# Rotation of split weight buffers in the MLP's Strassen GEMMs, placement of the down projection's Strassen step, and delays of the interleaved transposes

A Trainium2 kernel in Tile, reviewed for correctness before it was run.

## The reference

~~~python
import jax, jax.numpy as jnp
from jax import lax
import numpy as np
import math
D_MODEL = 2048
BATCH = 1
SEQ = 256
DEPTH = 1
N_META = 16
HEAD_DIM = 64
RWKV_HEADS = 16
RWKV_WIDTH = RWKV_HEADS * HEAD_DIM
FOX_HEADS = 16
FOX_WIDTH = FOX_HEADS * HEAD_DIM
DECAY_LORA = 96
AAA_LORA = 96
GATE_LORA = 256
D_FF = -(-8 * D_MODEL // (3 * 256)) * 256
Q_BLOCK = 128
RMS_EPS = 1e-6
GN_EPS = 64e-5
ATTN_SCALE = HEAD_DIM ** -0.5
RWKV_SPLITS = (RWKV_WIDTH, 2 * RWKV_WIDTH, 3 * RWKV_WIDTH,
               3 * RWKV_WIDTH + DECAY_LORA, 3 * RWKV_WIDTH + DECAY_LORA + AAA_LORA)
RWKV_COLS = 3 * RWKV_WIDTH + DECAY_LORA + AAA_LORA + GATE_LORA
FOX_SPLITS = (FOX_WIDTH, 2 * FOX_WIDTH, 3 * FOX_WIDTH)
FOX_COLS = 3 * FOX_WIDTH + FOX_HEADS
N_IN = RWKV_COLS + FOX_COLS + 2 * D_MODEL
F32 = jnp.float32
def _rms(x, g):
    xf = x.astype(F32)
    xf = xf * lax.rsqrt(jnp.mean(xf * xf, axis=-1, keepdims=True) + RMS_EPS)
    return xf.astype(x.dtype) * g
def _wkv7_scan(r, w, k, v, a, b):
    B, L, H, N = r.shape
    def step(S, inp):
        r_t, w_t, k_t, v_t, a_t, b_t = inp
        sa = jnp.einsum('bhvk,bhk->bhv', S, a_t)
        S = (S * w_t[:, :, None, :] + sa[..., None] * b_t[:, :, None, :]
             + v_t[..., None] * k_t[:, :, None, :])
        return S, jnp.einsum('bhvk,bhk->bhv', S, r_t)
    xs = tuple(jnp.swapaxes(t, 0, 1) for t in (r, w, k, v, a, b))
    _, y = lax.scan(step, jnp.zeros((B, H, N, N), F32), xs)
    return jnp.swapaxes(y, 0, 1)
def _rwkv7(z, w0, w2, a0, a2, g2, k_k, k_a, r_k, gn_w, gn_b):
    B, L, _ = z.shape
    r, k, v, wd, ad, gd = jnp.split(z, RWKV_SPLITS, axis=-1)
    w_log = -jax.nn.softplus(-(w0 + jnp.tanh(wd) @ w2).astype(F32)) - 0.5
    decay = jnp.exp(-jnp.exp(w_log))
    a = jax.nn.sigmoid((a0 + ad @ a2).astype(F32))
    g = jax.nn.sigmoid(gd) @ g2
    heads = lambda t: t.reshape(B, L, RWKV_HEADS, HEAD_DIM)
    kk = heads((k * k_k).astype(F32))
    kk = kk / jnp.maximum(jnp.sqrt(jnp.sum(kk * kk, axis=-1, keepdims=True)), 1e-12)
    kf = k.astype(F32) * (1.0 + (a - 1.0) * k_a.astype(F32))
    rh, kh, vh, ah, dh = heads(r.astype(F32)), heads(kf), heads(v.astype(F32)), heads(a), heads(decay)
    y = _wkv7_scan(rh, dh, kh, vh, -kk, kk * ah)
    mu = jnp.mean(y, axis=-1, keepdims=True)
    var = jnp.mean(jnp.square(y - mu), axis=-1, keepdims=True)
    y = (y - mu) * lax.rsqrt(var + GN_EPS)
    y = y * gn_w.astype(F32).reshape(RWKV_HEADS, HEAD_DIM) + gn_b.astype(F32).reshape(RWKV_HEADS, HEAD_DIM)
    y = y + jnp.sum(rh * kh * r_k.astype(F32), axis=-1, keepdims=True) * vh
    return y.reshape(B, L, RWKV_WIDTH).astype(z.dtype) * g
def _fox(z, q_g, k_g, f_bias):
    B, L, _ = z.shape
    q, k, v, fl = jnp.split(z, FOX_SPLITS, axis=-1)
    q = _rms(q.reshape(B, L, FOX_HEADS, HEAD_DIM), q_g)
    k = _rms(k.reshape(B, L, FOX_HEADS, HEAD_DIM), k_g)
    v = v.reshape(B, L, FOX_HEADS, HEAD_DIM)
    log_f = jax.nn.log_sigmoid(fl.astype(F32) + f_bias.astype(F32))
    c = jnp.swapaxes(jnp.cumsum(log_f, axis=1), 1, 2)
    bounds = [(0, N_META)] + [(s, min(s + Q_BLOCK, L)) for s in range(N_META, L, Q_BLOCK)]
    outs = []
    for s, e in bounds:
        sc = jnp.einsum('bqhd,bkhd->bhqk', q[:, s:e], k[:, :e]).astype(F32) * ATTN_SCALE
        sc = sc + c[:, :, s:e, None] - c[:, :, None, :e]
        causal = jnp.arange(s, e)[:, None] >= jnp.arange(e)[None, :]
        p = jax.nn.softmax(jnp.where(causal, sc, -jnp.inf), axis=-1)
        outs.append(jnp.einsum('bhqk,bkhd->bqhd', p.astype(v.dtype), v[:, :e]))
    return jnp.concatenate(outs, axis=1).reshape(B, L, FOX_WIDTH)
def _layer(h, n1, w_in, mu, w0, w2, a0, a2, g2, k_k, k_a, r_k, gn_w, gn_b,
           q_g, k_g, f_bias, w_a, w_b, w_o, n2, w_gu, w_dn):
    xn = _rms(h, n1)
    proj = xn @ w_in
    z_rwkv, z_fox, z_gate = jnp.split(proj, (RWKV_COLS, RWKV_COLS + FOX_COLS), axis=-1)
    z_prev = jnp.pad(z_rwkv, ((0, 0), (1, 0), (0, 0)))[:, :-1]
    z_rwkv = z_rwkv + (z_prev - z_rwkv) * mu
    y_a = _rwkv7(z_rwkv, w0, w2, a0, a2, g2, k_k, k_a, r_k, gn_w, gn_b)
    y_b = _fox(z_fox, q_g, k_g, f_bias)
    gates = jax.nn.sigmoid(z_gate.astype(F32)).astype(h.dtype)
    g_a, g_b = jnp.split(gates, 2, axis=-1)
    merged = g_a * (y_a @ w_a) + g_b * (y_b @ w_b)
    h = h + merged @ w_o
    gate, up = jnp.split(_rms(h, n2) @ w_gu, 2, axis=-1)
    return h + (jax.nn.silu(gate) * up) @ w_dn
def first_inputs(seed: int = 0) -> dict:
    key = jax.random.key(seed)
    ks = jax.random.split(key, 24)
    nrm = lambda k, shape, scale: jax.random.normal(k, shape, F32) * scale
    Dp = DEPTH
    return {
        'x': nrm(ks[0], (BATCH, SEQ, D_MODEL), 1.0),
        'meta_tokens': nrm(ks[1], (N_META, D_MODEL), 1.0),
        'norm1_g': 1.0 + nrm(ks[2], (Dp, D_MODEL), 0.05),
        'w_in': nrm(ks[3], (Dp, D_MODEL, N_IN), D_MODEL ** -0.5),
        'rwkv_mu': jax.random.uniform(ks[4], (Dp, RWKV_COLS), F32, 0.0, 1.0),
        'rwkv_w0': jax.random.uniform(ks[5], (Dp, RWKV_WIDTH), F32, -5.0, -1.0),
        'rwkv_w2': nrm(ks[6], (Dp, DECAY_LORA, RWKV_WIDTH), 0.5 * DECAY_LORA ** -0.5),
        'rwkv_a0': nrm(ks[7], (Dp, RWKV_WIDTH), 0.1),
        'rwkv_a2': nrm(ks[8], (Dp, AAA_LORA, RWKV_WIDTH), 0.5 * AAA_LORA ** -0.5),
        'rwkv_g2': nrm(ks[9], (Dp, GATE_LORA, RWKV_WIDTH), GATE_LORA ** -0.5),
        'rwkv_k_k': 0.85 + nrm(ks[10], (Dp, RWKV_WIDTH), 0.05),
        'rwkv_k_a': 1.0 + nrm(ks[11], (Dp, RWKV_WIDTH), 0.05),
        'rwkv_r_k': nrm(ks[12], (Dp, RWKV_HEADS, HEAD_DIM), 0.1),
        'rwkv_gn_w': 1.0 + nrm(ks[13], (Dp, RWKV_WIDTH), 0.05),
        'rwkv_gn_b': nrm(ks[14], (Dp, RWKV_WIDTH), 0.01),
        'fox_q_norm_g': 1.0 + nrm(ks[15], (Dp, HEAD_DIM), 0.05),
        'fox_k_norm_g': 1.0 + nrm(ks[16], (Dp, HEAD_DIM), 0.05),
        'fox_f_bias': jax.random.uniform(ks[17], (Dp, FOX_HEADS), F32, 1.0, 4.0),
        'w_branch_a': nrm(ks[18], (Dp, RWKV_WIDTH, D_MODEL), RWKV_WIDTH ** -0.5),
        'w_branch_b': nrm(ks[19], (Dp, FOX_WIDTH, D_MODEL), FOX_WIDTH ** -0.5),
        'w_o': nrm(ks[20], (Dp, D_MODEL, D_MODEL), D_MODEL ** -0.5),
        'norm2_g': 1.0 + nrm(ks[21], (Dp, D_MODEL), 0.05),
        'w_gate_up': nrm(ks[22], (Dp, D_MODEL, 2 * D_FF), D_MODEL ** -0.5),
        'w_down': nrm(ks[23], (Dp, D_FF, D_MODEL), D_FF ** -0.5),
    }
def first_block(x, meta_tokens, norm1_g, w_in, rwkv_mu, rwkv_w0, rwkv_w2, rwkv_a0, rwkv_a2,
              rwkv_g2, rwkv_k_k, rwkv_k_a, rwkv_r_k, rwkv_gn_w, rwkv_gn_b, fox_q_norm_g,
              fox_k_norm_g, fox_f_bias, w_branch_a, w_branch_b, w_o, norm2_g, w_gate_up, w_down):
    B = x.shape[0]
    meta = jnp.broadcast_to(meta_tokens.astype(x.dtype)[None], (B, N_META, D_MODEL))
    h = jnp.concatenate([meta, x], axis=1)
    for l in range(DEPTH):
        h = _layer(h, norm1_g[l], w_in[l], rwkv_mu[l], rwkv_w0[l], rwkv_w2[l], rwkv_a0[l],
                   rwkv_a2[l], rwkv_g2[l], rwkv_k_k[l], rwkv_k_a[l], rwkv_r_k[l], rwkv_gn_w[l],
                   rwkv_gn_b[l], fox_q_norm_g[l], fox_k_norm_g[l], fox_f_bias[l], w_branch_a[l],
                   w_branch_b[l], w_o[l], norm2_g[l], w_gate_up[l], w_down[l])
    return h[:, N_META:]
CHUNK = 64
EPS = 1e-6
SB_HEADS = 8
SB_HEAD_DIM = 128
SB_WIDTH = SB_HEADS * SB_HEAD_DIM
MLA_HEADS = 8
MLA_NOPE_DIM = 128
MLA_ROPE_DIM = 64
MLA_QK_DIM = MLA_NOPE_DIM + MLA_ROPE_DIM
MLA_V_DIM = 128
MLA_WIDTH = MLA_HEADS * MLA_V_DIM
Q_LORA_RANK = 512
KV_LORA_RANK = 256
ROPE_THETA = 10000.0
D_MIX = SB_WIDTH + MLA_WIDTH
IN_SPLITS = (SB_WIDTH, SB_WIDTH, SB_WIDTH, SB_WIDTH,
             Q_LORA_RANK, KV_LORA_RANK, MLA_ROPE_DIM, MLA_WIDTH)
D_IN = sum(IN_SPLITS)
def rms_norm(x, w):
    xf = x.astype(jnp.float32)
    y = xf * lax.rsqrt(jnp.mean(xf * xf, axis=-1, keepdims=True) + EPS)
    return (y * w.astype(jnp.float32)).astype(x.dtype)
def rope_tables(positions):
    inv_freq = ROPE_THETA ** (-jnp.arange(0, MLA_ROPE_DIM, 2, dtype=jnp.float32) / MLA_ROPE_DIM)
    ang = positions.astype(jnp.float32)[..., None] * inv_freq
    return jnp.cos(ang), jnp.sin(ang)
def apply_rope(x, cos, sin):
    x1, x2 = jnp.split(x.astype(jnp.float32), 2, axis=-1)
    out = jnp.concatenate([x1 * cos - x2 * sin, x2 * cos + x1 * sin], axis=-1)
    return out.astype(x.dtype)
def to_heads(t, n_heads):
    b, s, _ = t.shape
    return t.reshape(b, s, n_heads, -1).transpose(0, 2, 1, 3)
def from_heads(t):
    b, h, s, d = t.shape
    return t.transpose(0, 2, 1, 3).reshape(b, s, h * d)
def stick_breaking_attention(q, k, v):
    seq, d = q.shape[2], q.shape[3]
    scale = 1.0 / math.sqrt(d)
    outs = []
    for b0 in range(0, seq, Q_BLOCK):
        kl = b0 + Q_BLOCK
        z = jnp.einsum('bhqd,bhkd->bhqk', q[:, :, b0:kl], k[:, :, :kl]).astype(jnp.float32) * scale
        t_idx = b0 + jnp.arange(Q_BLOCK)[:, None]
        s_idx = jnp.arange(kl)[None, :]
        before = s_idx < t_idx
        log_keep = jnp.where(before, jax.nn.log_sigmoid(-z), 0.0)
        later = lax.cumsum(log_keep, axis=3, reverse=True) - log_keep
        a = jnp.where(before, jnp.exp(jax.nn.log_sigmoid(z) + later), 0.0)
        outs.append(jnp.einsum('bhqk,bhkd->bhqd', a.astype(v.dtype), v[:, :, :kl]))
    return jnp.concatenate(outs, axis=2)
def chunk_causal_softmax_attention(q, k, v):
    seq, d = q.shape[2], q.shape[3]
    scale = 1.0 / math.sqrt(d)
    outs = []
    for b0 in range(0, seq, Q_BLOCK):
        kl = b0 + Q_BLOCK
        s_ = jnp.einsum('bhqd,bhkd->bhqk', q[:, :, b0:kl], k[:, :, :kl]).astype(jnp.float32) * scale
        t_chunk = (b0 + jnp.arange(Q_BLOCK))[:, None] // CHUNK
        s_chunk = jnp.arange(kl)[None, :] // CHUNK
        s_ = jnp.where(s_chunk <= t_chunk, s_, -jnp.inf)
        p = jax.nn.softmax(s_, axis=-1)
        outs.append(jnp.einsum('bhqk,bhkd->bhqd', p.astype(v.dtype), v[:, :, :kl]))
    return jnp.concatenate(outs, axis=2)
def hybrid_layer(x, cos, sin, pre_norm_w, w_in, q_norm_w, w_q_up, kv_norm_w, w_kv_up, w_out, post_norm_w):
    b, s, _ = x.shape
    h = rms_norm(x, pre_norm_w)
    proj = h @ w_in
    split_pts = tuple(int(i) for i in np.cumsum(IN_SPLITS)[:-1])
    sb_q, sb_k, sb_v, sb_gate, c_q, c_kv, k_rope, mla_gate = jnp.split(proj, split_pts, axis=-1)
    o_a = from_heads(stick_breaking_attention(to_heads(sb_q, SB_HEADS),
                                              to_heads(sb_k, SB_HEADS),
                                              to_heads(sb_v, SB_HEADS)))
    q_full = (rms_norm(c_q, q_norm_w) @ w_q_up).reshape(b, s, MLA_HEADS, MLA_QK_DIM)
    q_nope, q_rot = jnp.split(q_full, [MLA_NOPE_DIM], axis=-1)
    q_rot = apply_rope(q_rot, cos[:, :, None, :], sin[:, :, None, :])
    kv = (rms_norm(c_kv, kv_norm_w) @ w_kv_up).reshape(b, s, MLA_HEADS, MLA_NOPE_DIM + MLA_V_DIM)
    k_nope, v_mla = jnp.split(kv, [MLA_NOPE_DIM], axis=-1)
    k_rot = apply_rope(k_rope, cos, sin)
    k_rot = jnp.broadcast_to(k_rot[:, :, None, :], (b, s, MLA_HEADS, MLA_ROPE_DIM))
    q_mla = jnp.concatenate([q_nope, q_rot], axis=-1).transpose(0, 2, 1, 3)
    k_mla = jnp.concatenate([k_nope, k_rot], axis=-1).transpose(0, 2, 1, 3)
    o_b = from_heads(chunk_causal_softmax_attention(q_mla, k_mla, v_mla.transpose(0, 2, 1, 3)))
    mixed = jnp.concatenate([o_a * jax.nn.silu(sb_gate), o_b * jax.nn.silu(mla_gate)], axis=-1)
    y = mixed @ w_out
    return x + rms_norm(y, post_norm_w)
def second_inputs(seed: int = 0) -> dict:
    key = jax.random.key(seed)
    ks = jax.random.split(key, 12)
    f32 = jnp.float32
    x = jax.random.normal(ks[0], (BATCH, SEQ, D_MODEL), f32)
    positions = jnp.broadcast_to(jnp.arange(SEQ, dtype=jnp.int32)[None, :], (BATCH, SEQ))
    pre_norm_w = 1.0 + 0.05 * jax.random.normal(ks[1], (DEPTH, D_MODEL), f32)
    w_in = jax.random.normal(ks[2], (DEPTH, D_MODEL, D_IN), f32) * D_MODEL ** -0.5
    q_norm_w = 1.0 + 0.05 * jax.random.normal(ks[3], (DEPTH, Q_LORA_RANK), f32)
    w_q_up = jax.random.normal(ks[4], (DEPTH, Q_LORA_RANK, MLA_HEADS * MLA_QK_DIM), f32) * Q_LORA_RANK ** -0.5
    kv_norm_w = 1.0 + 0.05 * jax.random.normal(ks[5], (DEPTH, KV_LORA_RANK), f32)
    w_kv_up = jax.random.normal(ks[6], (DEPTH, KV_LORA_RANK, MLA_HEADS * (MLA_NOPE_DIM + MLA_V_DIM)), f32) * KV_LORA_RANK ** -0.5
    w_out = jax.random.normal(ks[7], (DEPTH, D_MIX, D_MODEL), f32) * D_MIX ** -0.5
    post_norm_w = 1.0 + 0.05 * jax.random.normal(ks[8], (DEPTH, D_MODEL), f32)
    return {'x': x, 'positions': positions, 'pre_norm_w': pre_norm_w, 'w_in': w_in,
            'q_norm_w': q_norm_w, 'w_q_up': w_q_up, 'kv_norm_w': kv_norm_w, 'w_kv_up': w_kv_up,
            'w_out': w_out, 'post_norm_w': post_norm_w}
def second_block(x, positions, pre_norm_w, w_in, q_norm_w, w_q_up, kv_norm_w, w_kv_up, w_out, post_norm_w):
    cos, sin = rope_tables(positions)
    for i in range(DEPTH):
        x = hybrid_layer(x, cos, sin, pre_norm_w[i], w_in[i], q_norm_w[i], w_q_up[i],
                         kv_norm_w[i], w_kv_up[i], w_out[i], post_norm_w[i])
    return x
def setup_inputs(seed=0):
    out = dict(first_inputs(seed))
    for name, value in second_inputs(seed + 1).items():
        if name != "x":
            out[name + "_2"] = value
    return out
def reference(
    x, meta_tokens, norm1_g, w_in, rwkv_mu, rwkv_w0, rwkv_w2, rwkv_a0, rwkv_a2, rwkv_g2,
    rwkv_k_k, rwkv_k_a, rwkv_r_k, rwkv_gn_w, rwkv_gn_b, fox_q_norm_g, fox_k_norm_g, fox_f_bias,
    w_branch_a, w_branch_b, w_o, norm2_g, w_gate_up, w_down, positions_2, pre_norm_w_2, w_in_2,
    q_norm_w_2, w_q_up_2, kv_norm_w_2, w_kv_up_2, w_out_2, post_norm_w_2,
):
    x = first_block(
        x, meta_tokens, norm1_g, w_in, rwkv_mu, rwkv_w0, rwkv_w2, rwkv_a0, rwkv_a2, rwkv_g2,
        rwkv_k_k, rwkv_k_a, rwkv_r_k, rwkv_gn_w, rwkv_gn_b, fox_q_norm_g, fox_k_norm_g,
        fox_f_bias, w_branch_a, w_branch_b, w_o, norm2_g, w_gate_up, w_down,
    )
    return second_block(
        x, positions_2, pre_norm_w_2, w_in_2, q_norm_w_2, w_q_up_2, kv_norm_w_2, w_kv_up_2,
        w_out_2, post_norm_w_2,
    )
_drawn_inputs = setup_inputs
def setup_inputs(seed=0):
    import zlib
    import numpy as np
    out = dict(_drawn_inputs(seed))
    spreads = {}
    factors = {'rwkv_w2': 5.021,
     'rwkv_a0': 3.316,
     'rwkv_k_k': 4.471,
     'rwkv_k_a': 2.691,
     'rwkv_gn_w': 2.726,
     'rwkv_gn_b': 8.0,
     'fox_q_norm_g': 6.286,
     'fox_k_norm_g': 4.678,
     'q_norm_w_2': 7.92,
     'kv_norm_w_2': 5.388}
    for name, (base, spread) in spreads.items():
        noise = np.random.default_rng([zlib.crc32(name.encode()), seed]).standard_normal(out[name].shape)
        drawn = base * np.exp(spread * noise) if base else spread * noise
        out[name] = __import__('jax').numpy.asarray(drawn.astype(out[name].dtype))
    for name, factor in factors.items():
        out[name] = (out[name] * factor).astype(out[name].dtype)
    return out
~~~

## The kernel before

This version passed the check below.

Parts that the change does not touch are left out, as marked.

~~~python
from contextlib import ExitStack
import numpy as np
import concourse.bass as bass
import concourse.tile as tile
from concourse import mybir
F32 = mybir.dt.float32
F32R = mybir.dt.float32r
I32 = mybir.dt.int32
AF = mybir.ActivationFunctionType
ALU = mybir.AluOpType
AX = mybir.AxisListType
D = 2048
SEQ = 256
META = 16
L = SEQ + META
LP = 288
DFF = 5632
HD = 64
KAPPA = float(np.exp(-0.5))
AHEAD = 300
GATES = ((), (4,), (5,), (6, 7, 0, 1, 2, 3))
BANKS = {"g": 4, "q": 2, "f": 2}
NEG = -1.0e30
BIG = 3.0e38
_VEC = {}
# ... lines 26 to 34 left out
NVEC = _vec_layout()
MAGIC = 12582912.0
# ... lines 37 to 45 left out
TWO_PI = _two_pi_parts()
def _constants():
# ... lines 48 to 55 left out
    c["mmask"] = np.tile(pm < np.arange(32)[None, :], (1, 2)).astype(f)
# ... lines 57 to 85 left out
def prep(i):
    a = {}
    A = np.ascontiguousarray
# ... lines 89 to 102 left out
    parts = {
# ... lines 104 to 106 left out
        "qg": np.tile(np.asarray(i["fox_q_norm_g"])[0], 2)[:, None],
        "kg": np.tile(np.asarray(i["fox_k_norm_g"])[0], 2)[:, None],
# ... lines 109 to 124 left out
    def wA(w, kpc):
        K, N = w.shape
        kt = K // 128
        return A(w.reshape(kt // kpc, kpc, 128, N // 128, 128).transpose(3, 0, 2, 1, 4))
    def wB(w, n=512):
        K, N = w.shape
# ... lines 131 to 147 left out
    a["w_gu"] = wB(np.asarray(i["w_gate_up"])[0])
    a["w_dn"] = wB(np.asarray(i["w_down"])[0])
    w = np.asarray(i["w_in_2"])[0]
    a["w2_qk"] = wA(w[:, :2048], 8)
# ... lines 152 to 166 left out
def body(tc, a, out):
    nc = tc.nc
    V, S, P, G = nc.vector, nc.scalar, nc.tensor, nc.gpsimd
    QD = nc.sync
    PSUM = bass.MemoryType.PSUM
    with ExitStack() as top:
        pool = lambda name, bufs=1, **k: top.enter_context(tc.tile_pool(name=name, bufs=bufs, **k))
# ... lines 174 to 177 left out
        dp = top.enter_context(tc.tile_pool(name="dp", bufs=1, space=bass.MemoryType.DRAM))
        def T(p, shape, tag, dt=F32, bufs=None):
            k = {} if bufs is None else {"bufs": bufs}
            return p.tile(list(shape), dt, tag=tag, name=tag, **k)
        def bank(tag="q"):
            return pg.tile([128, 512], F32, tag=tag, name=tag, bufs=BANKS[tag])
        def split(src, hi, lo):
            S.copy(hi, src)
            V.tensor_tensor(out=lo, in0=src, in1=hi.bitcast(F32), op=ALU.subtract)
        more_raw, latest = [], [None]
        def wload(src, n, m, ahead=AHEAD, dst=None, parts=1, between=None):
            f = n * m
            flip = len(more_raw) == 2 and more_raw[1]
            if len(more_raw) == 2:
                more_raw[1] = not flip
            raw = T(more_raw[0], [128, 1024], "raw2", bufs=3) if flip else T(wp, [128, 1024], "raw", bufs=3)
            hi, lo = dst or (T(wp, [128, 1024], k, F32R, bufs=3) for k in ("hi", "lo"))
            r3 = lambda t: t[:, :f].rearrange("p (n m) -> p n m", m=m)
            with tc.high_priority(offset=ahead):
                for i in range(parts):
                    ns, fs = slice(i * n // parts, (i + 1) * n // parts), slice(i * f // parts, (i + 1) * f // parts)
                    latest[0] = nc.sync.dma_start(r3(raw)[:, ns], src[:, ns])
                    if between and i == 0:
                        between()
                    split(raw[:, fs], hi[:, fs], lo[:, fs])
            return r3(hi), r3(lo)
        now, tasks = [0.0], []
        def pump():
            while True:
                due = [k_ for k_ in tasks if k_[0] <= now[0]]
                if not due:
                    return
                k_ = min(due, key=lambda k_: k_[0])
                try:
                    k_[0] = now[0] + next(k_[1])
                except StopIteration:
                    tasks.remove(k_)
        def spawn(task):
            tasks.append([now[0], task])
            pump()
        def mm(o, l, r, start=True, stop=True, **k):
            P.matmul(o, l, r, start=start, stop=stop, **k)
            now[0] += (12 + int(np.prod(r.shape[1:])) * (1 if r.dtype == F32R else 4) / 2.4) / 1e3
        def tr(o, i, eye):
            P.transpose(o, i, eye)
            now[0] += 0.11
        def mm3(o, l, r, start, stop):
            mm(o, l[0], r[0], start, False)
            mm(o, l[0], r[1], False, False)
            mm(o, l[1], r[0], False, stop)
        def gemm_a(chunks, kpc, x, m, n):
            ps = bank("g")
            nk = len(chunks) * kpc
            for ci, src in enumerate(chunks):
                w = wload(src, kpc, m)
                for j in range(kpc):
                    kt = ci * kpc + j
                    mm3(ps[:m, :n], [t[:, j] for t in w], x(kt), kt == 0, kt == nk - 1)
                    pump()
            return ps[:m, :n]
        def gemm_b(chunks, x, n=512, kt0=0):
            ps = [bank("g") for _ in range(2)]
            nk = 2 * len(chunks)
            for ci, src in enumerate(chunks):
                w = wload(src, 2, n)
                for j in range(2):
                    kt = 2 * ci + j
                    xx = x(kt0 + kt)
                    for t in range(2):
                        sl = slice(128 * t, 128 * t + 128)
                        mm3(ps[t][:, :n], [v[:, sl] for v in xx], [v[:, j] for v in w], kt == 0, kt == nk - 1)
                        pump()
            return [p[:, :n] for p in ps]
        ch = lambda w, g, c0, c1: [w[g, c] for c in range(c0, c1)]
        turn_ = [0, -1]
        def raw_w(src):
            turn_[0] ^= 1
            raw = T(wp, [128, 1024], "raw", bufs=3) if turn_[0] else T(more_raw[0], [128, 1024], "raw2", bufs=3)
            latest[0] = nc.sync.dma_start(raw.rearrange("p (n m) -> p n m", m=512), src)
            return raw
        def halves_w(raw, p, extra):
            i = turn_[1] = (turn_[1] + 1) % 5
            if i % 2 == 0:
                hi, lo = (T(wp, [128, 1024], k, F32R, bufs=3) for k in ("hi", "lo"))
            else:
                hi, lo = extra[:, i - 1], extra[:, i]
            split(raw, hi, lo)
            return tuple(t.rearrange("p (n m) -> p n m", m=512) for t in (hi, lo))
        def sums_x(xs, c, h, p, dst):
            af = T(p, [128, 2, 2, 256], "T", bufs=3)
            for k in range(2):
                hi, lo = xs(c + k * h)
                G.tensor_tensor(out=af[:, k], in0=hi.bitcast(F32), in1=lo.bitcast(F32), op=ALU.add)
            blk = lambda t, k: af[:, k, :, 128 * t:128 * t + 128]
            sf = T(p, [128, 4, 2, 128], "T", bufs=3)
            G.tensor_tensor(out=sf[:, 0], in0=blk(1, 0), in1=blk(1, 1), op=ALU.add)
            G.tensor_tensor(out=sf[:, 1], in0=sf[:, 0], in1=blk(0, 0), op=ALU.subtract)
            G.tensor_tensor(out=sf[:, 2], in0=blk(0, 0), in1=blk(1, 0), op=ALU.subtract)
            G.tensor_tensor(out=sf[:, 3], in0=blk(0, 1), in1=sf[:, 1], op=ALU.subtract)
            split(sf, dst[0], dst[1])
        def gemm_s(c1, c2, xs, sx, p, extra, e0, e1):
            h = len(c1) // 2
            m1, m6, m7, m5 = (bank("g") for _ in range(4))
            m2, m3, m4, m8 = bank("q"), bank("q"), bank("f"), bank("f")
            used = set()
            def prod(ps, l, r, j, stop=False):
                mm3(ps, [v[:, j] for v in l], [v[:, j] for v in r], id(ps) not in used, stop and j == 1)
                used.add(id(ps))
                pump()
            blk = lambda t, c: [v[:, :, 128 * t:128 * t + 128] for v in xs(c)]
            last = max(sx)
            for c in range(h):
                end = c == h - 1
                if c in sx:
                    with tc.high_priority(offset=AHEAD):
                        b12, b11, b22, b21 = (raw_w(v) for v in (c2[c], c1[c], c2[c + h], c1[c + h]))
                        t1, t2, t4 = (T(p, [128, 1024], "T", bufs=3) for _ in range(3))
                        V.tensor_tensor(out=t1, in0=b12, in1=b11, op=ALU.subtract)
                        V.tensor_tensor(out=b12, in0=b22, in1=b12, op=ALU.subtract)
                        V.tensor_tensor(out=t2, in0=b22, in1=t1, op=ALU.subtract)
                        V.tensor_tensor(out=t4, in0=b21, in1=t2, op=ALU.subtract)
                    s_ = [[v[:, k] for v in sx[c]] for k in range(4)]
                    stop = c == last
                    for ps, l, r, st in (
                        (m1, blk(0, c), b11, stop), (m2, blk(0, c + h), b21, False), (m3, s_[3], b22, False),
                        (m5, s_[0], t1, stop), (m7, s_[2], b12, stop), (m6, s_[1], t2, stop), (m4, blk(1, c + h), t4, False),
                    ):
                        with tc.high_priority(offset=AHEAD):
                            r = halves_w(r, p, extra)
                        for j in range(2):
                            prod(ps, l, r, j, st)
                    if stop:
                        S.copy(e0[:, 0], m1)
                        V.tensor_tensor(out=e0[:, 1], in0=m6, in1=e0[:, 0], op=ALU.add)
                        V.tensor_tensor(out=e1[:, 0], in0=m5, in1=e0[:, 1], op=ALU.add)
                        V.tensor_tensor(out=e0[:, 1], in0=m7, in1=e0[:, 1], op=ALU.add)
                        V.tensor_tensor(out=e1[:, 1], in0=m5, in1=e0[:, 1], op=ALU.add)
                    continue
                for src, k, ps in ((c1[c], c, (m2, m4)), (c1[c + h], c + h, (m2, m4)), (c2[c], c, (m3, m8)), (c2[c + h], c + h, (m3, m8))):
                    with tc.high_priority(offset=AHEAD):
                        r = halves_w(raw_w(src), p, extra)
                    for j in range(2):
                        for t in range(2):
                            prod(ps[t], blk(t, k), r, j, end and k >= h)
                    if end and k >= h:
                        e_ = e0 if ps[0] is m2 else e1
                        for t in range(2):
                            V.tensor_tensor(out=e_[:, t], in0=ps[t], in1=e_[:, t], op=ALU.add)
        vec = T(cp, [128, NVEC], "vec")
        nc.sync.dma_start(vec, a["vecs"])
        vc = lambda name, j=0, p=slice(None): vec[p, _VEC[name][0] + j:_VEC[name][0] + j + 1]
        vs = lambda name: vec[:, _VEC[name][0]:sum(_VEC[name])]
        epst = T(cp, [128, 4], "eps")
        V.memset(epst[:, 0:1], 1e-6)
        V.memset(epst[:, 1:2], 64e-5)
        e6, egn = epst[:, 0:1], epst[:, 1:2]
        warm = T(cp, [128, 1], "warm")
        S.activation(warm, e6, AF.Copy)
        ident = T(cp, [128, 128], "ident")
        ones = T(cp, [128, 128], "ones")
        xh = T(xp, [128, 16, L], "X0", F32R)
        xl = T(xp, [128, 16, L], "X1", F32R)
        with ExitStack() as ph:
            x3 = ph.enter_context(tc.tile_pool(name="x3", bufs=1))
            rp = ph.enter_context(tc.tile_pool(name="rp", bufs=1))
            ph.enter_context(tc.manual_schedule(engines={mybir.EngineType.PE}))
            NTMP, RT0 = 7, META - 2
            def tmp():
                return T(rp, [128, 2, L], "t", bufs=NTMP)
            def tmpf(shape):
                return T(rp, shape, "c", bufs=4)
            def tmpo():
                return T(rp, [128, 2, L], "f", bufs=4)
            cst = T(rp, [128, NC1], "cst")
            C = lambda n: cst[:, COFF[n][0]:sum(COFF[n])]
            x4 = lambda: T(rp, [128, 4 * LP], "x4", bufs=4)
            wz = tmpf([128, 512])
            V.memset(wz, 0.0)
            ps = bank()
            for _ in range(3):
                mm(ps, wz[:, :128], wz)
            FIRST = ((0, 112, 0), (112, 96, 0), (208, 128, RT0))
            pf = [bank("g") for _ in FIRST]
            xs_ = []
            def squares(xr):
                S.activation(xr, xr, AF.Square)
# ... lines 364 to 389 left out
            def norm():
                yield 1.5
                ps = bank()
                for j in range(3):
                    mm(ps[:, :L], ones, xs_[j][:, 0], j == 0, False)
                for i in range(4):
                    mm(ps[:, :L], ones, xs_[3][:, i], False, i == 3)
                S.activation(rs, ps[:, :L], AF.Sqrt, bias=e6, scale=1.0 / D)
                V.reciprocal(rs, rs)
# ... lines 399 to 403 left out
                V.tensor_scalar(out=rsn[:, 2:4], in0=rsn[:, 0:2], scalar1=0.5, scalar2=None, op0=ALU.mult)
            spawn(norm())
            rks = T(rp, [128, 8, 2], "rks")
            G.dma_start(rks, a["rks"])
# ... lines 408 to 434 left out
            tw = T(rp, [96, 2, L], "tw", F32R)
            th = tmp()
            S.activation(th[:96, 0], lz[:96], AF.Tanh)
            split(th[:96, 0], tw[:, 0], tw[:, 1])
            fr = slice(96, 112)
            fx = tmp()
# ... lines 441 to 451 left out
            def gate_by_token():
# ... lines 453 to 456 left out
                V.tensor_copy(cq, ps[:, :32].rearrange("p (a b) -> p a b", b=16))
            spawn(gate_by_token())
            lz = T(rp, [128, L], "lz", bufs=2)
            shift(pf[1][:96, :L], 96, 1, lz[:96])
# ... lines 461 to 463 left out
            for j in range(2):
                lz = T(rp, [128, L], "lz", bufs=2)
                shift((pf[2][:, :L - RT0], gd1)[j], 128, 2 + j, lz[:, META:], RT0)
                th = tmp()
                half_tanh(th[:, 0, :SEQ], lz[:, META:], 0.0)
                split(th[:, 0, :SEQ], sg[:, 0, j], sg[:, 1, j])
            ydr = [T(dp, [4, 128, 512], "ydr%d" % k_) for k_ in range(2)]
            def to_units(src, dst, tag):
                ps = bank(tag)
                for j in range(2):
                    for t in range(2):
                        tr(ps[:, 256 * j + 128 * t:256 * j + 128 * t + 128], src[:, t, 128 * j:128 * j + 128], ident)
                ys = tmpf([128, 512])
                S.copy(ys, ps)
# ... lines 478 to 495 left out
            def rwkv(q, kz, rz, vz):
# ... lines 497 to 499 left out
                for dst, sl, tx, hb in ((sgm, 0, tw, 0), (av, 1, ta, 8)):
                    for j in range(2):
                        ps = bank("f")
                        mm3(ps[:, :L], [w[:96, sl, 128 * j:128 * j + 128] for w in wl], [tx[:, 0], tx[:, 1]], True, True)
                        S.activation(dst[:, j], ps[:, :L], AF.Tanh, bias=hv[:, hb + 2 * q + j:hb + 2 * q + j + 1], scale=0.5)
                        yield 0.8
# ... lines 506 to 513 left out
                for j in range(2):
                    for c0, c1 in ((0, 16), (16, 80), (80, 144), (144, 208), (208, 272)):
                        V.tensor_tensor_scan(out=cs[:, j, c0:c1], data0=ones[:, :c1 - c0], data1=sgm[:, j, c0:c1], initial=0.0, op0=ALU.mult, op1=ALU.add)
                V.tensor_tensor(out=sgm, in0=cs, in1=sgm, op=ALU.subtract)
                pinv, pprev = cs, sgm
# ... lines 519 to 534 left out
                ar, bk = (x4().rearrange("p (j t) -> p j t", j=2) for _ in range(2))
                def halves(dst, k_, x0, x1, meta=True):
                    real = lambda x: x[:, :, META:].rearrange("p j (c t) -> p j c t", t=64)
                    for j in range(2):
# ... lines 539 to 543 left out
                halves(ar, 0, kk, pprev)
                halves(ar, 1, rz, pp, False)
                V.scalar_tensor_tensor(out=kk, in0=kk, scalar=-1.0, in1=av, op0=ALU.mult, op1=ALU.mult)
                halves(bk, 0, kk, pinv)
# ... lines 548 to 563 left out
                for e in range(2):
                    V.tensor_tensor(out=gtm.rearrange("p (j e) t -> p e j t", e=2)[:, e], in0=pe[e][:64, :64].rearrange("p (a b) -> p a b", b=32), in1=C("mmask")[:64, :64].rearrange("p (a b) -> p a b", b=32), op=ALU.mult)
                for c2 in range(2):
                    yield 2.0
                    pe = [bank() for _ in range(2)]
                    for c in range(2):
                        s0 = 64 + 128 * (2 * c2 + c)
                        for j in range(2):
                            for e in range(2):
                                o = 256 * j + 128 * c
                                mm(pe[e][:, o:o + 128], bk[rows[e], j, s0:s0 + 128], ar[rows[e], j, s0:s0 + 128])
                    for e in range(2):
                        V.tensor_tensor(out=gt[:, :, 2 * c2:2 * c2 + 2, e], in0=pe[e].rearrange("p (j c t) -> p j c t", j=2, c=2), in1=gm, op=ALU.mult)
                hd_ = T(dp, [36, 32, 32], "hd", bufs=2)
                for d in range(2):
# ... lines 579 to 689 left out
                for c in range(-1, 4):
# ... lines 691 to 736 left out
                    if c >= 0:
                        for e in range(2):
                            for j in range(2):
                                h = 2 * j + e
                                mm(ps[rows[1 - j], 64 * h:64 * h + 64], gt[:, j, c, e, rows[1 - j]], uv[:, c, h], False, True, skip_group_check=True)
                        for j in range(2):
                            S.copy(yn[rows[c % 2], c // 2, 128 * j:128 * j + 128], ps[rows[1 - j], 128 * j:128 * j + 128])
# ... lines 744 to 778 left out
            def fox(q, qn, kn, vz):
# ... lines 780 to 822 left out
                for j in range(2):
# ... lines 824 to 863 left out
                    yb = bank("f")
                    mm(yb[:, :256], vd[:, 128 * j:128 * j + 128], pm, True, False, skip_group_check=True)
                    for e in range(2):
                        mm(yb[64 * e:64 * e + 64, :256], vn[:, 0, 128 * j + 64 * e:128 * j + 64 * e + 64], pts[e][:, 0:256], False, False, skip_group_check=True)
                    for e in range(2):
                        mm(yb[64 * e:64 * e + 64, 128:256], vn[:, 1, 128 * j + 64 * e:128 * j + 64 * e + 64], pts[e][:, 256:384], False, True, skip_group_check=True)
                    S.copy(ys[:, 256 * j:256 * j + 256], yb[:, :256])
                G.dma_start(ydr[1][q], ys)
            gdr = T(dp, [8, 128, 2, 512], "gdr")
            def gate(n):
                ps = gemm_b(ch(a["w_g"], n, 0, 8), xr_)
                g_ = T(wp, [128, 2, 512], "gate", bufs=1)
                for t in range(2):
# ... lines 877 to 879 left out
            for q, gates in enumerate(GATES):
                spawn(rwkv(q, *rwkv_in(q)))
                spawn(fox(q, *fox_in()))
                for n in gates:
                    gate(n)
# ... lines 885 to 889 left out
        def bank2():
            flip[0] ^= 1
            return bank("qf"[flip[0]])
        def nat_to_t(src, hi, lo, kt0, gain=None, banks=None):
            n = src.shape[2] // 128
            for k in range(0, n, 2):
                m = min(2, n - k)
                ps = banks[k // 2] if banks else bank2()
                for j in range(m):
                    for t in range(2):
                        o = 256 * j + 128 * t
                        tr(ps[:, o:o + 128], src[:, t, 128 * (k + j):128 * (k + j) + 128], ident)
                if gain is None:
                    split(ps[:, :256 * m].rearrange("p (a b) -> p a b", b=256), hi[:, kt0 + k:kt0 + k + m], lo[:, kt0 + k:kt0 + k + m])
                    continue
                for j in range(m):
                    kt = kt0 + k + j
                    pj = ps[:, 256 * j:256 * j + 256]
                    S.activation(hi[:, kt], pj, AF.Copy, scale=vc(gain, kt))
                    V.scalar_tensor_tensor(out=lo[:, kt], in0=pj, scalar=vc(gain, kt), in1=hi[:, kt].bitcast(F32), op0=ALU.mult, op1=ALU.subtract)
        def unit(tag, p):
            return T(p, [128, 16, 256], tag, F32R)
        hn = T(yp, [128, 2, D], "Y2")
        with ExitStack() as ph:
            mp = ph.enter_context(tc.tile_pool(name="mp", bufs=2))
# ... lines 915 to 920 left out
            for b in (1, 0):
                w_, u_ = br[b]
                for k in range(2):
                    raw = T(wp, [128, 1024], "raw", bufs=3)
                    nc.sync.dma_start(raw.rearrange("p (q f) -> p q f", f=512), ydr[b][2 * k:2 * k + 2].rearrange("q p f -> p q f"))
                    r3_ = raw.rearrange("p (k t) -> p k t", t=256)
                    split(r3_, u_[:, 0, 4 * k:4 * k + 4], u_[:, 1, 4 * k:4 * k + 4])
                for n in range(4):
                    g_ = T(wp, [128, 2, 512], "gate", bufs=1)
                    G.dma_start(g_, gdr[4 * b + n])
                    ps = gemm_b(ch(w_, n, 0, 4), lambda kt: (u_[:, 0, kt], u_[:, 1, kt]))
                    sl = slice(512 * n, 512 * n + 512)
                    if b == 0:
                        with tc.issue_after(latest[0].ins):
                            nc.sync.dma_start(hn[:, :, sl], a["xn"][:, :, sl])
                    for t in range(2):
                        if b:
# ... lines 938 to 944 left out
            def add_rows(ps, n, stat, p):
                sl = slice(512 * n, 512 * n + 512)
                for t in range(2):
                    V.tensor_tensor(out=hn[:, t, sl], in0=ps[t], in1=hn[:, t, sl], op=ALU.add)
                    if stat is not None:
                        junk = T(p, [128, 512], "junk") if p is mp else T(p, [128, 2, 512], "th", bufs=1)[:, 0]
                        S.activation(junk, hn[:, t, sl], AF.Square, accum_out=stat[:, t, n:n + 1])
            def rstd(stat, tag, n):
                r = T(cp, [128, 2], tag)
                V.tensor_reduce(out=r, in_=stat, axis=AX.X, op=ALU.add)
                S.activation(r, r, AF.Sqrt, bias=e6, scale=1.0 / n)
                V.reciprocal(r, r)
                return r
            gh, gl = unit("X0", xp), unit("X1", xp)
            more_raw.extend((yp, True))
            for n in range(4):
                ps = gemm_b(ch(a["w_o"], n, 0, 8), lambda kt: (mh[:, kt], ml[:, kt]))
                add_rows(ps, n, sq2, mp)
                if n < 3:
                    nat_to_t(hn[:, :, 512 * n:512 * n + 512], gh, gl, 4 * n, "n2")
            r2 = rstd(sq2, "r2", D)
        with ExitStack() as ph:
            fp = ph.enter_context(tc.tile_pool(name="fp", bufs=2))
            order = ph.enter_context(ExitStack())
            order.enter_context(tc.manual_schedule(engines={mybir.EngineType.PE}))
            def later(delay, *args, **k):
                yield delay
                nat_to_t(*args, **k)
            sx = {1: tuple(T(fp, [128, 4, 2, 128], "S1", F32R, bufs=2) for _ in range(2))}
            fgh, fgl = gh, gl
            xg = lambda c: (fgh[:, 2 * c:2 * c + 2], fgl[:, 2 * c:2 * c + 2])
            sums_x(xg, 1, 4, fp, sx[1])
            spawn(later(2.5, hn[:, :, 3 * 512:], gh, gl, 12, "n2", banks=[bank("g"), bank("g")]))
            r2h = T(cp, [128, 2], "r2h")
            r2s = T(cp, [128, 2], "r2s")
            V.tensor_scalar(out=r2h, in0=r2, scalar1=0.5, scalar2=None, op0=ALU.mult)
            V.tensor_tensor(out=r2s, in0=r2, in1=r2h, op=ALU.mult)
            sq3 = T(cp, [128, 2, 4], "sq3")
            units = (("X2", yp), ("Y0", yp), ("Y1", yp)) * 2
            ui = 0
            extra = T(yp, [128, 4, 1024], "X3", F32R)
            for p0, p1 in ((0, 6), (6, 11)):
                hid = []
                for n in range(p0, p1):
                    if (n - p0) % 2 == 0:
                        hid.append(T(units[ui][1], [128, 2, 8, 256], units[ui][0], F32R))
                        ui += 1
                    e0, e1 = T(fp, [128, 2, 512], "e0", bufs=1), T(wp, [128, 2, 512], "gate", bufs=1)
                    gemm_s(ch(a["w_gu"], n, 0, 8), ch(a["w_gu"], 11 + n, 0, 8), xg, sx, fp, extra, e0, e1)
                    th = T(fp, [128, 2, 512], "th", bufs=1)
                    for t in range(2):
                        S.activation(th[:, t], e0[:, t], AF.Tanh, scale=r2h[:, t:t + 1])
                        V.scalar_tensor_tensor(out=th[:, t], in0=th[:, t], scalar=1.0, in1=e0[:, t], op0=ALU.add, op1=ALU.mult)
                        V.scalar_tensor_tensor(out=th[:, t], in0=e1[:, t], scalar=r2s[:, t:t + 1], in1=th[:, t], op0=ALU.mult, op1=ALU.mult)
                    hu = hid[-1]
                    spawn(later(7.0, th, hu[:, 0], hu[:, 1], 4 * ((n - p0) % 2), banks=[bank("g"), bank("g")]))
                last = p1 == 11
                if last:
                    gh, gl = unit("X0", xp), unit("X1", xp)
                xd = lambda c: tuple(hid[c // 4][:, k, 2 * (c % 4):2 * (c % 4) + 2] for k in range(2))
                sd = {1: tuple(T(fp, [128, 4, 2, 128], "S1d", F32R, bufs=2) for _ in range(2))}
                sums_x(xd, 1, p1 - p0, fp, sd[1])
                for n in (0, 2):
                    e0, e1 = T(fp, [128, 2, 512], "e0", bufs=1), T(wp, [128, 2, 512], "gate", bufs=1)
                    gemm_s(ch(a["w_dn"], n, 2 * p0, 2 * p1), ch(a["w_dn"], n + 1, 2 * p0, 2 * p1), xd, sd, fp, extra, e0, e1)
                    for k, e_ in ((n, e0), (n + 1, e1)):
                        add_rows([e_[:, 0], e_[:, 1]], k, sq3 if last else None, fp)
                        if last and n == 0:
                            spawn(later(4.0 + 2 * k, hn[:, :, 512 * k:512 * k + 512], gh, gl, 4 * k, "np", banks=[bank("g"), bank("g")]))
            while tasks:
                now[0] += 0.5
                pump()
            order.close()
            for k in (2, 3):
                nat_to_t(hn[:, :, 512 * k:512 * k + 512], gh, gl, 4 * k, "np")
            r3 = rstd(sq3, "r3", D)
        with ExitStack() as ph:
            bp = ph.enter_context(tc.tile_pool(name="bp", bufs=1))
            cst2 = T(bp, [128, NC2], "cst2")
            G.dma_start(cst2, a["cst2"])
            C2 = lambda n: cst2[:, COFF2[n][0]:sum(COFF2[n])]
            hk = lambda kt: (gh[:, kt], gl[:, kt])
            nat = lambda: T(bp, [128, 2, 512], "nat", bufs=2)
            a3 = lambda shape: T(bp, shape, "a3", bufs=6)
            pos = T(bp, [128, 2], "pos", I32)
            G.dma_start(pos, a["pos"])
            posf = T(bp, [128, 2], "posf")
            V.tensor_copy(posf, pos)
            ang = T(bp, [128, 4, 32], "ang")
            n0, n1 = T(bp, [128, 2, 32], "n0"), T(bp, [128, 2, 32], "n1")
            for t in range(2):
                V.tensor_scalar(out=ang[:, t], in0=C2("freq"), scalar1=posf[:, t:t + 1], scalar2=None, op0=ALU.mult)
            aa = ang[:, 0:2]
            V.tensor_scalar(out=n0, in0=aa, scalar1=INV2PI, scalar2=MAGIC, op0=ALU.mult, op1=ALU.add)
            V.tensor_scalar(out=n0, in0=n0, scalar1=MAGIC, scalar2=None, op0=ALU.subtract)
            V.tensor_scalar(out=n1, in0=n0, scalar1=1.0 / 2048, scalar2=MAGIC, op0=ALU.mult, op1=ALU.add)
            V.tensor_scalar(out=n1, in0=n1, scalar1=MAGIC, scalar2=2048.0, op0=ALU.subtract, op1=ALU.mult)
            V.tensor_tensor(out=n0, in0=n0, in1=n1, op=ALU.subtract)
            for part in TWO_PI:
                for nn in (n1, n0):
                    V.scalar_tensor_tensor(out=aa, in0=nn, scalar=-part, in1=aa, op0=ALU.mult, op1=ALU.add)
            V.tensor_scalar(out=ang[:, 2:4], in0=aa, scalar1=float(np.pi / 2), scalar2=None, op0=ALU.add)
            V.tensor_scalar(out=n0, in0=ang[:, 2:4], scalar1=float(np.pi), scalar2=float(-2 * np.pi), op0=ALU.is_gt, op1=ALU.mult)
            V.tensor_tensor(out=ang[:, 2:4], in0=ang[:, 2:4], in1=n0, op=ALU.add)
            V.tensor_scalar(out=ang, in0=ang, scalar1=3.1415925, scalar2=-3.1415925, op0=ALU.min, op1=ALU.max)
            trig = T(bp, [128, 4, 32], "trig")
            S.activation(trig, ang, AF.Sin)
            cos2 = T(bp, [128, 2, 64], "cos2")
            sin2 = T(bp, [128, 2, 64], "sin2")
            for k in range(2):
                V.tensor_copy(cos2[:, :, 32 * k:32 * k + 32], trig[:, 2:4])
                V.tensor_scalar(out=sin2[:, :, 32 * k:32 * k + 32], in0=trig[:, 0:2], scalar1=2.0 * k - 1.0, scalar2=None, op0=ALU.mult)
            r3b = T(bp, [128, 2, SEQ], "r3b")
            ps = bank2()
# ... lines 1059 to 1065 left out
            V.tensor_scalar(out=r3h, in0=r3, scalar1=0.5, scalar2=None, op0=ALU.mult)
            def latent(ps, n, gain, hi, lo):
                z = nat()[:, :, :n]
                ss = T(bp, [128, 2], "lss", bufs=2)
# ... lines 1070 to 1075 left out
                for t in range(2):
                    V.tensor_scalar(out=z[:, t], in0=z[:, t], scalar1=ss[:, t:t + 1], scalar2=None, op0=ALU.mult)
                nat_to_t(z, hi, lo, 0, gain)
            lat = T(yp, [128, 12, 256], "Y1", F32R)
            cqh, cql, cvh, cvl = lat[:, 0:4], lat[:, 4:8], lat[:, 8:10], lat[:, 10:12]
            ps = gemm_b(ch(a["w2_cq"], 0, 0, 8), hk)
            latent(ps, 512, "qn", cqh, cql)
            ps = gemm_b(ch(a["w2_ckv"], 0, 0, 8), hk, 320)
            latent(ps, 256, "kvn", cvh, cvl)
            def rope(dst, src, nh):
                r4 = lambda x: x.rearrange("p t (h d) -> p t h d", d=64)
                d4, s4 = r4(dst), r4(src)
                sw = r4(nat()[:, :, :nh * 64])
                for t in range(2):
# ... lines 1090 to 1108 left out
            for n in range(2):
                ps = gemm_b(ch(a["w2_v"], n, 0, 8), hk)
                for t in range(2):
                    S.activation(vv[:, 0, t, 512 * n:512 * n + 512], ps[t], AF.Copy, scale=r3[:, t:t + 1])
# ... lines 1113 to 1120 left out
            for jj in range(2):
                w = wload(a["w_kn"][jj].rearrange("p a k m -> p (a k) m"), 8, 128)
                for b in range(4):
# ... lines 1124 to 1126 left out
                    S.copy(qkn[:, 8 + 4 * jj + b], ps[:, :256])
            ps = gemm_b(ch(a["w_qr"], 0, 0, 2), lambda kt: (cqh[:, kt], cql[:, kt]))
            qraw, qrot = T(wp, [128, 2, 512], "gate", bufs=1), nat()
            for t in range(2):
# ... lines 1131 to 1140 left out
            for n in range(2):
                ps = gemm_b(ch(a["w_kvv"], n, 0, 1), lambda kt: (cvh[:, kt], cvl[:, kt]))
                for t in range(2):
                    S.copy(vv[:, 1, t, 512 * n:512 * n + 512], ps[t])
            mx = T(yp, [128, 2, D], "Y1")
            RNG = (slice(0, 128), slice(128, 384))
            def values(at, br, h, scl):
# ... lines 1148 to 1154 left out
                mm(po[:, 0:128], pt[:, 0:128], vv[:, br, 0, sl])
                mm(po[:, 128:256], pt[:, 128:256], vv[:, br, 0, sl], True, False)
                mm(po[:, 128:256], pt[:, 256:384], vv[:, br, 1, sl], False, True)
                o = mx[:, :, 1024 * br + 128 * h:1024 * br + 128 * h + 128]
                p3 = po[:, :256].rearrange("p (a b) -> p a b", b=128)
# ... lines 1160 to 1164 left out
            for h in range(8):
# ... lines 1166 to 1186 left out
                for t in range(2):
                    tq = slice(128 * t, 128 * t + 128)
                    n = 128 + 128 * t
                    mm(ps[:, RNG[t]], qkn[:, h, tq], qkn[:, 8 + h, :n], True, False)
                    mm(ps[:, RNG[t]], qr[:, h // 2, tq], kr[:, h % 2, :n], False, True)
                sm = a3([128, 384])
                st = T(bp, [128, 4, 2], "st", bufs=2)
# ... lines 1194 to 1201 left out
            for n in range(4):
                ps = gemm_b(ch(a["w2_sg"] if n < 2 else a["w2_mg"], n % 2, 0, 8), hk)
                g_ = T(wp, [128, 2, 512], "gate", bufs=1)
                for t in range(2):
# ... lines 1206 to 1211 left out
            for n in range(4):
# ... lines 1213 to 1220 left out
                if n < 3:
                    ps = gemm_b(ch(a["w_out"], n, 0, 8), xm)
                    for t in range(2):
                        finish(t, ps[t])
# ... lines 1225 to 1232 left out
                for t in range(2):
# ... lines 1234 to 1241 left out
                    for m in range(4):
                        sl = slice(512 * m, 512 * m + 512)
                        V.scalar_tensor_tensor(out=yy[:, t, sl], in0=yy[:, t, sl], scalar=r4, in1=hn[:, t, sl], op0=ALU.mult, op1=ALU.add)
                        nc.sync.dma_start(out[0, 128 * t:128 * t + 128, sl], yy[:, t, sl])
                        sl = slice(512 * n, 512 * n + 512)
def kernel(**inputs):
    import concourse.bacc as bacc
    from concourse.bass_utils import run_bass_kernel_spmd
    nc = bacc.Bacc("TRN2", target_bir_lowering=False, num_devices=1)
    arrays, aps = {}, {}
    for name, v in prep(inputs).items():
        arrays["in_" + name] = v
        aps[name] = nc.dram_tensor("in_" + name, v.shape, mybir.dt.from_np(v.dtype), kind="ExternalInput").ap()
    out = nc.dram_tensor("out_0_dram", (1, SEQ, D), F32, kind="ExternalOutput").ap()
    with tile.TileContext(nc, schedule_with_timeline_sim=True) as tc:
        body(tc, aps, out)
    r = run_bass_kernel_spmd(nc, [arrays], core_ids=[0])
    return r.results[0]["out_0_dram"]
~~~

## The change

The change gives the gate/up GEMMs a sixth pair of high/low weight buffers, so that splitting the next weights can run further ahead of TensorE. The pair takes the SBUF that used to hold the down projection's operand sums. During the down projection the same pair carries those sums and the rotation falls back to five pairs. The down projection's Strassen step moves from chunk 1 to chunk 2, which leaves time for the last gate/up matmuls to release the pair and for the sums to be built, and the delayed transposes are pushed back slightly.

~~~diff
--- before.py
+++ after.py
@@ -254,14 +254,18 @@
             turn_[0] ^= 1
             raw = T(wp, [128, 1024], "raw", bufs=3) if turn_[0] else T(more_raw[0], [128, 1024], "raw2", bufs=3)
             latest[0] = nc.sync.dma_start(raw.rearrange("p (n m) -> p n m", m=512), src)
             return raw
-        def halves_w(raw, p, extra):
-            i = turn_[1] = (turn_[1] + 1) % 5
+        def halves_w(raw, p, extra, six):
+            i = turn_[1] = (turn_[1] + 1) % 6
+            if i == 1 and not six:
+                i = turn_[1] = 2
             if i % 2 == 0:
                 hi, lo = (T(wp, [128, 1024], k, F32R, bufs=3) for k in ("hi", "lo"))
+            elif i == 1:
+                hi, lo = (T(p, [128, 1024], k, F32R, bufs=1) for k in ("hi2", "lo2"))
             else:
-                hi, lo = extra[:, i - 1], extra[:, i]
+                hi, lo = extra[:, i - 3], extra[:, i - 2]
             split(raw, hi, lo)
             return tuple(t.rearrange("p (n m) -> p n m", m=512) for t in (hi, lo))
         def sums_x(xs, c, h, p, dst):
             af = T(p, [128, 2, 2, 256], "T", bufs=3)
@@ -274,9 +278,9 @@
             G.tensor_tensor(out=sf[:, 1], in0=sf[:, 0], in1=blk(0, 0), op=ALU.subtract)
             G.tensor_tensor(out=sf[:, 2], in0=blk(0, 0), in1=blk(1, 0), op=ALU.subtract)
             G.tensor_tensor(out=sf[:, 3], in0=blk(0, 1), in1=sf[:, 1], op=ALU.subtract)
             split(sf, dst[0], dst[1])
-        def gemm_s(c1, c2, xs, sx, p, extra, e0, e1):
+        def gemm_s(c1, c2, xs, sx, p, extra, e0, e1, six=True):
             h = len(c1) // 2
             m1, m6, m7, m5 = (bank("g") for _ in range(4))
             m2, m3, m4, m8 = bank("q"), bank("q"), bank("f"), bank("f")
             used = set()
@@ -302,9 +306,9 @@
                         (m1, blk(0, c), b11, stop), (m2, blk(0, c + h), b21, False), (m3, s_[3], b22, False),
                         (m5, s_[0], t1, stop), (m7, s_[2], b12, stop), (m6, s_[1], t2, stop), (m4, blk(1, c + h), t4, False),
                     ):
                         with tc.high_priority(offset=AHEAD):
-                            r = halves_w(r, p, extra)
+                            r = halves_w(r, p, extra, six)
                         for j in range(2):
                             prod(ps, l, r, j, st)
                     if stop:
                         S.copy(e0[:, 0], m1)
@@ -314,9 +318,9 @@
                         V.tensor_tensor(out=e1[:, 1], in0=m5, in1=e0[:, 1], op=ALU.add)
                     continue
                 for src, k, ps in ((c1[c], c, (m2, m4)), (c1[c + h], c + h, (m2, m4)), (c2[c], c, (m3, m8)), (c2[c + h], c + h, (m3, m8))):
                     with tc.high_priority(offset=AHEAD):
-                        r = halves_w(raw_w(src), p, extra)
+                        r = halves_w(raw_w(src), p, extra, six)
                     for j in range(2):
                         for t in range(2):
                             prod(ps[t], blk(t, k), r, j, end and k >= h)
                     if end and k >= h:
@@ -996,22 +1000,22 @@
                         S.activation(th[:, t], e0[:, t], AF.Tanh, scale=r2h[:, t:t + 1])
                         V.scalar_tensor_tensor(out=th[:, t], in0=th[:, t], scalar=1.0, in1=e0[:, t], op0=ALU.add, op1=ALU.mult)
                         V.scalar_tensor_tensor(out=th[:, t], in0=e1[:, t], scalar=r2s[:, t:t + 1], in1=th[:, t], op0=ALU.mult, op1=ALU.mult)
                     hu = hid[-1]
-                    spawn(later(7.0, th, hu[:, 0], hu[:, 1], 4 * ((n - p0) % 2), banks=[bank("g"), bank("g")]))
+                    spawn(later(8.0, th, hu[:, 0], hu[:, 1], 4 * ((n - p0) % 2), banks=[bank("g"), bank("g")]))
                 last = p1 == 11
                 if last:
                     gh, gl = unit("X0", xp), unit("X1", xp)
                 xd = lambda c: tuple(hid[c // 4][:, k, 2 * (c % 4):2 * (c % 4) + 2] for k in range(2))
-                sd = {1: tuple(T(fp, [128, 4, 2, 128], "S1d", F32R, bufs=2) for _ in range(2))}
-                sums_x(xd, 1, p1 - p0, fp, sd[1])
+                sd = {2: tuple(T(fp, [128, 1024], k, F32R, bufs=1).rearrange("p (s k t) -> p s k t", s=4, t=128) for k in ("hi2", "lo2"))}
+                sums_x(xd, 2, p1 - p0, fp, sd[2])
                 for n in (0, 2):
                     e0, e1 = T(fp, [128, 2, 512], "e0", bufs=1), T(wp, [128, 2, 512], "gate", bufs=1)
-                    gemm_s(ch(a["w_dn"], n, 2 * p0, 2 * p1), ch(a["w_dn"], n + 1, 2 * p0, 2 * p1), xd, sd, fp, extra, e0, e1)
+                    gemm_s(ch(a["w_dn"], n, 2 * p0, 2 * p1), ch(a["w_dn"], n + 1, 2 * p0, 2 * p1), xd, sd, fp, extra, e0, e1, six=False)
                     for k, e_ in ((n, e0), (n + 1, e1)):
                         add_rows([e_[:, 0], e_[:, 1]], k, sq3 if last else None, fp)
                         if last and n == 0:
-                            spawn(later(4.0 + 2 * k, hn[:, :, 512 * k:512 * k + 512], gh, gl, 4 * k, "np", banks=[bank("g"), bank("g")]))
+                            spawn(later(6.0 + 2 * k, hn[:, :, 512 * k:512 * k + 512], gh, gl, 4 * k, "np", banks=[bank("g"), bank("g")]))
             while tasks:
                 now[0] += 0.5
                 pump()
             order.close()
~~~

## The check

The check is the build for the chip, then a run in the instruction-level simulator with its race detector on. The run must end, and the outputs must be finite and agree with the reference within bounds. The ways it can end:

A. it passes
B. a data race: two accesses to the same memory (SBUF, PSUM or DRAM) that nothing orders, a PSUM bank conflict among them
C. a semaphore race: a wait that different increments can meet, or an increment or clear that is not ordered with a wait and can change what the wait sees
D. deadlock or hang: instructions wait on each other for ever, whether the build finds the cycle, the simulator stops, or the run times out
E. NaN or inf turns up in an output or on the way
F. wrong values: finite, but they differ from the reference by more than the check allows
G. a read of memory that was never written or still holds another tile's data, or an access out of bounds
H. the build refuses the kernel: no space, an operand or instruction that the hardware rules do not allow, or a check of the builder such as low-precision accumulation
I. the chip stops the program with an error

## The review, before the run

**The `hi2`/`lo2` slot.** This deserves the least trust: one slot per tag now serves two purposes.
- In gate/up, `halves_w` makes a new tile when `i == 1`. The matmuls of that weight follow at once in the trace, so in code order the tile is dead before the next `i == 1`.
- In the down projection, `sd` owns the slot from `sums_x` until chunk 2 of the `n == 2` call. Both `w_dn` calls pass `six=False`, and `if i == 1 and not six: i = turn_[1] = 2` keeps `halves_w` off these tags meanwhile.
- Round two's gate/up makes its `hi2` after the last read of `sd`, and the second `sd` comes after `n == 10`.

At most one tile per tag is live in trace order. `high_priority` cannot reverse first writes within a tag, so the earliest unscheduled instruction always finds a slot. If the last gate/up weight lands on `i == 1`, `sd` only waits for matmuls that sit earlier in PE order.

**Rotation.** With `six`, 0, 2 and 4 use `hi`/`lo` (three slots each), 1 uses the new pair, 3 uses `extra[:, 2 - 2]` and `extra[:, 1]`, and 5 uses `extra[:, 2]` and `extra[:, 3]`. Without it the order is 0, 2, 3, 4, 5. No index leaves `extra`'s four rows, and Tile orders their reuse.

**Space and shape.** `S1d` took two slots of 1024 fp32, 8 KiB per partition. `hi2` plus `lo2` take the same 8 KiB. The rearrange with `s=4, t=128` gives `k=2`, the old `[128, 4, 2, 128]` layout. Both uses share shape, dtype and `bufs=1`.

**Moving the Strassen step.** `sd`'s key, the argument of `sums_x` and `last = max(sx)` all become 2. `h` is 6 and then 5, so chunk 2 is never the `end` chunk. `m2`, `m3`, `m4` and `m8` start in chunk 0 and stay open through chunk 2, where all but `m8` accumulate. `m1`, `m5`, `m6` and `m7` start and stop in chunk 2. `e0` and `e1` are filled there, before the final adds. `used` sets the start flag once per bank.

**Are the inputs of the sums written?**
- Round one reads chunks 2 and 8. Chunk 8 is the first quarter of `hid[2]`, written by the task of `n = 4`, which runs inside the GEMM of `n = 5`.
- Round two reads chunks 2 and 7. Chunk 7 is `hid[1][:, k, 6:8]`, written by the task of `n = 9` inside `n = 10`.
- The last task of each round is still pending when `sums_x` is traced, but it writes chunks 10–11, first needed at c = 4, or 8–9, first needed at c = 3.

**Delays.** One matmul adds 12 + 512/2.4 = 225 ns to `now`. A plain chunk has 16 `prod` calls of three matmuls, 10.8 µs. A delay of 8.0 fires after about the twelfth `prod` of chunk 0, before any read of those `hid` parts. The `np` tasks at 6.0 and 8.0 also fall in chunk 0 of the `n == 2` call.

**PSUM.** A task needs two `g` banks and finishes its reads within `nat_to_t`. The four Strassen `g` banks are first written in chunk 1 or 2, and those of the previous call were drained at its `stop`. Four slots suffice in code order. `q` and `f` still hold two accumulators each.

**Other slots.** `T` has three slots: `af` and `sf` are dead before `t1`, `t2` and `t4`. The four Strassen raw tiles still split two and two over `raw` and `raw2`. `th` is read by its task before `add_rows` makes a new one as `junk`.

**Semaphores.** None is written by hand here. Tile derives every wait from the traced accesses.

**Numerics.** The same Winograd formulas act on another pair of K chunks of the same size, with the same three-pass products. Only rounding changes.

The remaining doubt is a scheduler stall caused by the single shared slot, which the trace-order argument closes.

A 91%, B 1%, C 1%, D 3%, E 0.5%, F 1.5%, G 1%, H 0.8%, I 0.2%
Forecast: A

## The result

The version passed the check. It also gave the right result on a Trainium2 chip.

## An earlier try

An earlier version of this change read memory that it had not written, or went out of bounds:

~~~text
RuntimeError: Attempt to read data for sbuf tensor Y1_13293 (id: 1719) accessed memory that's potentially conflicting with
  - Y1_10414 (line 181, 
~~~

From that version to this one:

~~~diff
--- before.py
+++ after.py
@@ -1000,20 +1000,20 @@
                         S.activation(th[:, t], e0[:, t], AF.Tanh, scale=r2h[:, t:t + 1])
                         V.scalar_tensor_tensor(out=th[:, t], in0=th[:, t], scalar=1.0, in1=e0[:, t], op0=ALU.add, op1=ALU.mult)
                         V.scalar_tensor_tensor(out=th[:, t], in0=e1[:, t], scalar=r2s[:, t:t + 1], in1=th[:, t], op0=ALU.mult, op1=ALU.mult)
                     hu = hid[-1]
                     spawn(later(8.0, th, hu[:, 0], hu[:, 1], 4 * ((n - p0) % 2), banks=[bank("g"), bank("g")]))
                 last = p1 == 11
                 if last:
                     gh, gl = unit("X0", xp), unit("X1", xp)
                 xd = lambda c: tuple(hid[c // 4][:, k, 2 * (c % 4):2 * (c % 4) + 2] for k in range(2))
-                sd = {3: tuple(T(fp, [128, 1024], k, F32R, bufs=1).rearrange("p (s k t) -> p s k t", s=4, t=128) for k in ("hi2", "lo2"))}
-                sums_x(xd, 3, p1 - p0, fp, sd[3])
+                sd = {2: tuple(T(fp, [128, 1024], k, F32R, bufs=1).rearrange("p (s k t) -> p s k t", s=4, t=128) for k in ("hi2", "lo2"))}
+                sums_x(xd, 2, p1 - p0, fp, sd[2])
                 for n in (0, 2):
                     e0, e1 = T(fp, [128, 2, 512], "e0", bufs=1), T(wp, [128, 2, 512], "gate", bufs=1)
                     gemm_s(ch(a["w_dn"], n, 2 * p0, 2 * p1), ch(a["w_dn"], n + 1, 2 * p0, 2 * p1), xd, sd, fp, extra, e0, e1, six=False)
                     for k, e_ in ((n, e0), (n + 1, e1)):
                         add_rows([e_[:, 0], e_[:, 1]], k, sq3 if last else None, fp)
                         if last and n == 0:
                             spawn(later(6.0 + 2 * k, hn[:, :, 512 * k:512 * k + 512], gh, gl, 4 * k, "np", banks=[bank("g"), bank("g")]))
             while tasks:
                 now[0] += 0.5
~~~

## Which parts matter

Each of these was run through the same check:

- the change without its part at lines 1005 to 1013 (from `sd = {1: tuple(T(fp, [128, 4, 2, 128], "S1d", F32R, bufs=2) for _ in r`) of the kernel before: was refused by the build ("ValueError: Not enough space for pool "fp" with 44 kb per partition, max_allocated=0 in MemoryType.SB. There was 40 kb per partition left /   Pool allocated at kernel.py:971 /   line 1261, in kernel: body(tc, aps, out)")

## Why

**The inputs of the operand sums.** This is the place where an earlier try failed. `sums_x(xd, c, p1 - p0, ...)` reads chunks `c` and `c + h`, and it is traced while the last GEMM's transpose task is still waiting out its 8.0 delay. Each gate/up trip `n` writes two chunks through its task.

- Round one (`h = 6`): `n = 4` writes chunks 8–9 and `n = 5`, still pending, writes 10–11. So `c + 6` may be at most 9.
- Round two (`h = 5`): `n = 9` writes chunks 6–7 and `n = 10`, still pending, writes 8–9. So `c + 5` may be at most 7.

The new key 2 reads chunk 8 in round one and chunk 7 in round two. Both were written by a task that ran inside the following gate/up GEMM.

The earlier try used key 3. Round one then reads chunk 9, which is written. Round two reads chunk 8, the start of `hid[2]`, before its first write. `units` gives that tile the tag `Y1`, the same tag as round one's `hid[2]`. This fits the message: a read of one `Y1` tile met bytes that still belonged to another `Y1` tile. The message is cut short and left-out lines may also use `Y1`, so the two tile numbers are not counted to trips.

**The shared slot `hi2`/`lo2`.** `sd` now takes the single slot of each tag. In code order its holder comes first: the matmuls of the last gate/up weight with `i == 1`. The split inside `sums_x` comes later and waits for them. During the down projection `sd` lives until chunk 2 of the `n == 2` call, and `if i == 1 and not six: i = turn_[1] = 2` keeps new weights off the slot. Without `six=False`, a down-projection weight would ask for the slot while `sd` still had readers later in TensorE's fixed order. That weight's matmuls stand before those readers, so neither could proceed (not run).

**Space.** With the part at lines 1005 to 1013 left out, `S1d` stays and the build refuses pool `fp`: 44 kb wanted, 40 kb left. The tags add up exactly: `e0` 4, `th` 4, `T` 12, `S1` 8, `S1d` 8, `hi2` and `lo2` 8. Dropping `S1d` gives 36. A separate `S1d` beside the sixth pair therefore does not fit in `fp` at these buffer counts.

**Delays against the four `g` banks.** A Strassen step holds all four `g` slots until its `if stop:` copy and adds drain them. A transpose task needs two `g` banks. A plain chunk costs 16 products of three matmuls at 225 ns, about 10.8 µs. Delays of 8.0, and 6.0 and 8.0 for the `np` tasks, fall inside chunk 0, before any Strassen step at chunk 1 or 2. In a gate/up GEMM, a delay that ended after `m6`'s first product, when all four banks are written, and before its second would put transposes ahead of matmuls that the drains wait for (not run).

**Accumulation.** `used` gives each bank one start flag, and `last = max(sx)` becomes 2. `h` is 6 and 5, so chunk 2 is never the `end` chunk, and `e0`/`e1` are filled before the final adds into them.

**Not settled.** No run shows the shared slot with key 1, the old 7.0 delay, or the new keys without `six=False`. So the evidence does not say whether the longer delays are needed for correctness or only for speed.

## On a chip

The simulator pass alone would leave open the chip's real timing and its fp32r rounding; the reported run gave the right result on a Trainium2 chip, which covers that run only. The Trainium skill's PSUM page says that one group's start flag clearing another's written bits gives wrong numbers with no error, so on a chip only a comparison with the reference shows it.

## The review in hindsight

The forecast was right. The deciding step was the list under "Are the inputs of the sums written?", which named for each round the trip that writes the chunk and the task still pending: "it writes chunks 10–11, first needed at c = 4, or 8–9, first needed at c = 3". That list holds the bound that the earlier try crossed, since key 3 makes round two's sums read chunk 8.

The space count of 8 KiB for 8 KiB also held. The refused build's 44 kb is what results when both pairs are kept.

One ranking was off. The review gave the least trust to the `hi2`/`lo2` slot, while the place that did fail under a neighbouring value was the choice of chunk. It did not say that 2 is the largest key round two allows, a margin of zero that `c + 5 <= 7` shows at once. The PSUM line also left one link unstated: the 8.0 delay ends inside chunk 0, before a gate/up Strassen step at chunk 1 starts to take the four `g` slots.

## What to carry to other kernels

When a step that reads ahead is moved to another chunk, list for every round which trip writes each chunk and which writes are still deferred when the read is traced. Check the round with the fewest chunks separately, because an index that is written in a long round may still be pending in a short one. When a new buffer is to take the place of an old one, add up the whole pool with and without the old tag; here both together asked for 44 kb where 40 were left.
